# A change to a kernel

A Trainium2 kernel in raw Bass. Each change is traced through the code before it is run; then its result is given, and at the end why.

## The inputs

From the reference program:

~~~python
D_MODEL = 1024
BATCH = 1
SEQ = 512
DEPTH = 1
CHUNK = 64
HEAD_DIM = 64
Q_BLOCK = 128
A_HEADS = 4
A_QK = A_HEADS * 2 * HEAD_DIM
A_WIDTH = A_HEADS * 2 * HEAD_DIM
B_HEADS = 8
B_KV_HEADS = 2
B_WINDOW_CHUNKS = 2
B_WIDTH = B_HEADS * HEAD_DIM
B_KV = B_KV_HEADS * HEAD_DIM
C_HEADS = 8
C_LEFT_CHUNKS = 8
C_WIDTH = C_HEADS * HEAD_DIM
C_MAX_REL = 256
C_REL_SIZE = C_MAX_REL + CHUNK
T5_BUCKETS = 32
T5_MAX_DIST = 128
D_FF = 2816
CONV_W = 3
N_BRANCHES = 3
EPS = 1e-6
NEG_INF = -1e30
IN_SIZES = [A_QK, A_QK, A_WIDTH, B_WIDTH, B_KV, B_KV, C_WIDTH, C_WIDTH, C_WIDTH]
IN_COLS = sum(IN_SIZES)
SPLIT_POINTS = [int(v) for v in np.cumsum(IN_SIZES)[:-1]]
kernel_name = "hybrid_gated_streaming_encoder"
_drawn_inputs = setup_inputs
def setup_inputs(seed: int = 0) -> dict:
    key = jax.random.key(seed)
    ks = jax.random.split(key, 24)
    def nrm(k, shape, scale):
        return jax.random.normal(k, shape, jnp.float32) * scale
    return {
        'x': nrm(ks[0], (BATCH, SEQ, D_MODEL), 1.0),
        'w_in': nrm(ks[1], (DEPTH, D_MODEL, IN_COLS), D_MODEL ** -0.5),
        'lambda_q1': nrm(ks[2], (DEPTH, HEAD_DIM), 0.1),
        'lambda_k1': nrm(ks[3], (DEPTH, HEAD_DIM), 0.1),
        'lambda_q2': nrm(ks[4], (DEPTH, HEAD_DIM), 0.1),
        'lambda_k2': nrm(ks[5], (DEPTH, HEAD_DIM), 0.1),
        'subln_g': 1.0 + nrm(ks[6], (DEPTH, 2 * HEAD_DIM), 0.02),
        't5_table': nrm(ks[7], (T5_BUCKETS, A_HEADS + B_HEADS), 0.5),
        'sinks': nrm(ks[8], (DEPTH, B_HEADS), 0.5),
        'c_rel_table': nrm(ks[9], (DEPTH, C_REL_SIZE, C_HEADS), 0.5),
        'w_proj_a': nrm(ks[10], (DEPTH, A_WIDTH, D_MODEL), A_WIDTH ** -0.5),
        'w_proj_b': nrm(ks[11], (DEPTH, B_WIDTH, D_MODEL), B_WIDTH ** -0.5),
        'w_proj_c': nrm(ks[12], (DEPTH, C_WIDTH, D_MODEL), C_WIDTH ** -0.5),
        'w_gate': nrm(ks[13], (DEPTH, D_MODEL, N_BRANCHES * D_MODEL), D_MODEL ** -0.5),
        'b_gate': nrm(ks[14], (DEPTH, N_BRANCHES * D_MODEL), 0.1),
        'w_out': nrm(ks[15], (DEPTH, D_MODEL, D_MODEL), D_MODEL ** -0.5),
        'g_pre_mix': 1.0 + nrm(ks[16], (DEPTH, D_MODEL), 0.02),
        'g_post_mix': 1.0 + nrm(ks[17], (DEPTH, D_MODEL), 0.02),
        'g_pre_ffn': 1.0 + nrm(ks[18], (DEPTH, D_MODEL), 0.02),
        'g_post_ffn': 1.0 + nrm(ks[19], (DEPTH, D_MODEL), 0.02),
        'w_ffn_up': nrm(ks[20], (DEPTH, D_MODEL, 2 * D_FF), D_MODEL ** -0.5),
        'conv_w': nrm(ks[21], (DEPTH, CONV_W, 2 * D_FF), CONV_W ** -0.5),
        'conv_b': nrm(ks[22], (DEPTH, 2 * D_FF), 0.02),
        'w_ffn_down': nrm(ks[23], (DEPTH, D_FF, D_MODEL), D_FF ** -0.5),
    }
def setup_inputs(seed=0):
    import zlib
    import numpy as np
    out = dict(_drawn_inputs(seed))
    spreads = {}
    factors = {'subln_g': 3.289,
     'sinks': 64.0,
     'g_post_mix': 3.477,
     'g_pre_ffn': 3.493,
     'g_post_ffn': 17.39,
     'conv_b': 3.564}
    for name, (base, spread) in spreads.items():
        noise = np.random.default_rng([zlib.crc32(name.encode()), seed]).standard_normal(out[name].shape)
        drawn = base * np.exp(spread * noise) if base else spread * noise
        out[name] = __import__('jax').numpy.asarray(drawn.astype(out[name].dtype))
    for name, factor in factors.items():
        out[name] = (out[name] * factor).astype(out[name].dtype)
    return out
~~~

## The kernel

This version passes the check below. Parts that the changes do not touch are left out, as marked.

~~~python
import concourse.bass as bass
from concourse import mybir
from contextlib import ExitStack
ALU = mybir.AluOpType
ACT = mybir.ActivationFunctionType
F32 = mybir.dt.float32
F32R = mybir.dt.float32r
P = 128
SEQ, D = 512, 1024
CHUNK = 64
KT = D // P
TT = SEQ // P
FF = 2816
FT = FF // P
A_HEADS, PAIR_HEADS = 4, 8
UNITS = 12
SLOTS = UNITS * TT
RING = 4
SLOT_CUTS = {"A": (0, 5, 11, 17, 24), "C": (0, 5, 10, 16, 24), "B": (0, 6, 11, 17, 24)}
WARM_UP = (28, 16)
EPS, SUB_EPS = 1e-6, 1e-5
LAM_INIT = 0.2
NEG = -1e30
LOWEST = -3.0e38
BIAS_LEN = SEQ - 1 + CHUNK
REL0 = SEQ - 1
DIAG = SEQ - P
QA, KA, VA, QB, KB, VB, QC, KC, VC = 0, 512, 1024, 1536, 2048, 2176, 2304, 2816, 3328
Y_HI, Y_LO = 0, UNITS
QK_PG, V_PG, PT_PG, K_LAST_PG = 24, 34, 38, 42
MIX_HI, MIX_LO = 24, 32
ACT_HI, ACT_LO = 0, FT
EARLY_PG = 16
N_PAGES = 2 * FT
SC_BANK, PT_BANK, O_BANK, G_BANK = 0, 2, 4, 6
P_PAGE, YTOK_PAGE, BIAS_PAGE = 0, 2, 4
T_ATT = 3 * 9 + 3 * 3 + 2
T_MIX = 4 * KT
T_OUT = KT
T_UP = 2 * FT
T_DOWN = FT
B_MIX = T_ATT
B_OUT = B_MIX + T_MIX
B_UP = B_OUT + T_OUT
B_DOWN = B_UP + T_UP
T_ALL = B_DOWN + T_DOWN
def branch(u):
    return "A" if u < 4 else "C" if u < 8 else "B"
def t5_runs(last):
    def bucket(rel):
        n = abs(rel)
        if n < 8:
            b = n
        else:
            b = 8
            while b < 15 and n * n >= 64 * 2 ** (b - 7):
                b += 1
        return b + (16 if rel > 0 else 0)
# ... lines 59 to 65 left out
def attention_gemms():
    tiles, steps = [], {-1: []}
    for kind in "qkv":
        steps[-1] += [(len(tiles), k) for k in range(KT)]
        tiles.append((kind, 0))
    gate = 0
    for u in range(UNITS):
# ... lines 73 to 78 left out
        else:
            mine = [("gate", gate), ("gate", gate + 1)]
        flat = [(len(tiles) + i, k) for i in range(len(mine)) for k in range(KT)]
        tiles += mine
        cuts = SLOT_CUTS[branch(u)] if len(flat) == 3 * KT else [len(flat) * qt // TT for qt in range(TT + 1)]
        for qt in range(TT):
            steps[4 * u + qt] = flat[cuts[qt]:cuts[qt + 1]]
    finish = {t: s for s, st in steps.items() for t, k in st if k == KT - 1}
    return tiles, steps, finish
TILES, STEPS, FINISH = attention_gemms()
QK_TILES = [t for t, (kind, _) in enumerate(TILES) if kind in "qk"]
def split_slot(t):
    return -1 if t < RING else FINISH[t - RING] + 1
def keys_of(u, qt):
    if branch(u) != "B":
        return 0, [(kt, 0, P) for kt in range(qt + 1)]
    if qt == 0:
        return 0, [(0, 0, P)]
    return qt * P - CHUNK, [(qt - 1, CHUNK, CHUNK), (qt, 0, P)]
def bias_index(u, m):
    return u if u < 4 else 4 + 2 * (u - 4) + m
def build_encoder(nc, x, w_in, lambda_q1, lambda_k1, lambda_q2, lambda_k2, subln_g, t5_table, sinks,
                  c_rel_table, w_proj_a, w_proj_b, w_proj_c, w_gate, b_gate, w_out, g_pre_mix,
                  g_post_mix, g_pre_ffn, g_post_ffn, w_ffn_up, conv_w, conv_b, w_ffn_down, out):
    x_rows = x[0].rearrange("(t p) d -> t p d", p=P)
    out_rows = out[0].rearrange("(t p) d -> t p d", p=P)
    win_v = w_in[0].rearrange("(k p) n -> p k n", p=P)
    gate_v = w_gate[0].rearrange("(k p) (c n) -> p k c n", p=P, n=P)
    proj_v = [w[0].rearrange("(k p) (c n) -> p k c n", p=P, n=P) for w in (w_proj_a, w_proj_b, w_proj_c)]
    wout_v = w_out[0].rearrange("(k p) n -> p k n", p=P)
    up_v = w_ffn_up[0].rearrange("(k p) (c n) -> p k c n", p=P, n=P)
    down_v = w_ffn_down[0].rearrange("(k p) n -> p k n", p=P)
    heads_all = A_HEADS + 2 * PAIR_HEADS
    bias_dram = nc.dram_tensor("bias_by_distance", [heads_all, BIAS_LEN], F32, kind="Internal")
    with ExitStack() as ctx:
        def sb(name, shape, dtype=F32):
            return ctx.enter_context(nc.sbuf_tensor(name, shape, dtype))
        def sem(name):
            return ctx.enter_context(nc.semaphore(name))
# ... lines 118 to 122 left out
        pages = sb("pages", [P, N_PAGES, 512], F32R)
# ... lines 124 to 152 left out
        psum = ctx.enter_context(nc.psum_tensor("banks", [P, 8, 512], F32))
# ... lines 154 to 167 left out
        def bank2(t):
            return psum[:, 2 * t:2 * t + 2, :].rearrange("p h n -> p (h n)")
        def turned_tokens(t, done):
            return bank2(TT - 1 - t if done == 0 else t).rearrange("p (k n) -> p k n", n=P)
        def junk(n, t):
            i = 2 * (2 * t + n - 1 if n in (1, 2) else t)
            return pages[:, i:i + 2, :].rearrange("p h n -> p (h n)")
        def split_tile(t):
            if B_UP <= t < B_UP + 2:
                i = EARLY_PG + 4 * (t - B_UP)
                return [pages[:, j:j + 2, :].rearrange("p h n -> p (h n)") for j in (i, i + 2)]
            return whi[:, t % RING, :], wlo[:, t % RING, :]
        def turned_rows(b):
            return psum[:, b, :].rearrange("p (t n) -> p t n", n=P)[:, :, ::-1]
        def tiled(page):
            return page.rearrange("p (t n) -> p t n", n=P)
        def v_page(u, part):
            return V_PG + 2 * ((u if u < 8 else 8) % 2) + part
        def q_page(u, m):
            return QK_PG + 5 * (u % 2) + m
        def q_lo_page(u):
            return QK_PG + 5 * (u % 2) + 2
        def k_page(u, m):
            return QK_PG + 5 * (u % 2) + 3 + m
        def k_shared_page(group, part):
            return (QK_PG + 2, K_LAST_PG)[group] + part
        def proj_bank(g):
            return O_BANK + 1 if g == 2 else G_BANK + g % 2
        def half_rows(m):
            return slice(CHUNK * m, CHUNK * (m + 1))
        x_loaded = [sem(f"x_loaded{t}") for t in range(TT)]
        small_loaded = [sem(f"small_loaded{i}") for i in range(9)]
        raw_loaded = [sem(f"raw_loaded{r}") for r in range(RING)]
        bias_loaded = [sem(f"bias_loaded{r}") for r in range(4)]
        dist_stored = sem("dist_stored")
        h_loaded = sem("h_loaded")
        gains_loaded = sem("gains_loaded")
        gain_ffn_loaded = sem("gain_ffn_loaded")
        stored = sem("stored")
        w_hi_done = sem("w_hi_done")
        w_lo_done = sem("w_lo_done")
        tile_used = sem("tile_used")
        ident_zero = sem("ident_zero")
        ident_done = sem("ident_done")
        mask_done = sem("mask_done")
        mask_b_done = sem("mask_b_done")
        squares = sem("squares")
        mean_done = sem("mean_done")
        rstd_done = sem("rstd_done")
        xs_done = sem("xs_done")
        xs_turned = sem("xs_turned")
        u_hi_done = sem("u_hi_done")
        u_lo_done = sem("u_lo_done")
        tables_turned = sem("tables_turned")
        tables_out = sem("tables_out")
        dist_done = sem("dist_done")
        lam_dots = sem("lam_dots")
        lam_exps = sem("lam_exps")
        lam_done = sem("lam_done")
# ... lines 227 to 245 left out
        y_lo = sem("y_lo")
        pv_done = sem("pv_done")
        y_part = sem("y_part")
        y_out = sem("y_out")
# ... lines 250 to 267 left out
        def norm_count(n, t):
            return (t + 1, 4 + 2 * t + 1, 4 + 2 * t + 2, 12 + t + 1)[n]
        def y_count(u, half):
            return u + 1 if u < 4 else 4 + 2 * (u - 4) + half + 1
        def y_parts(u, half):
            out = []
            for m in range(2):
                src = m if branch(u) == "C" else (u - 8) // 2
                bank = psum[CHUNK * src:CHUNK * (src + 1), O_BANK + half, :].rearrange("p (t m n) -> p t m n", t=2, m=2)
                out.append((bank[:, :, m, ::-1], slice(CHUNK * m, CHUNK * (m + 1)),
                            slice(2 * P * half, 2 * P * (half + 1))))
            return out
        @block.sync
        def _(sp):
            def load_x(t):
                sp.dma_start(x_tok[:, t, :], x_rows[t]).then_inc(x_loaded[t], 16)
# ... lines 284 to 286 left out
            def load_small():
                sp.dma_start(t5_in, t5_table).then_inc(small_loaded[0], 16)
                sp.dma_start(crel_in, c_rel_table[0].rearrange("(a p) h -> p a h", p=64)).then_inc(small_loaded[1], 16)
                sp.dma_start(conv_in[:, 0:3, :], conv_w[0].rearrange("c (j n) -> j c n", n=P)).then_inc(small_loaded[3], 16)
                sp.dma_start(conv_in[:, 3, :], conv_b[0].rearrange("(j n) -> j n", n=P)).then_inc(small_loaded[4], 16)
                sp.dma_start(bgate_in, b_gate[0].rearrange("(j n) -> j n", n=P)).then_inc(small_loaded[5], 16)
                for i, v in enumerate((lambda_q1, lambda_k1, lambda_q2, lambda_k2)):
                    sp.dma_start(lam_in[:, i, :], v[0].partition_broadcast(P)).then_inc(small_loaded[7], 16)
                sp.dma_start(sink[:], sinks[0].partition_broadcast(P)).then_inc(small_loaded[6], 16)
                sp.dma_start(sub_raw[:], subln_g[0].rearrange("(n a) -> n a", a=1)).then_inc(small_loaded[8], 16)
            def load(t, r, dst, src):
                sp.dma_start(dst[0], src[0]).then_inc(raw_loaded[r], 16)
                sp.dma_start(dst[1], src[1]).then_inc(raw_loaded[r], 16)
            def ring_free(t):
                sp.wait_ge(w_hi_done, t - RING + 1)
                sp.wait_ge(w_lo_done, t - RING + 1)
            def by_k(t, r, src, n=KT):
                h = n // 2
                load(t, r, (raw_k[:, r, 0:h, :], raw_k[:, r, h:n, :]), (src[:, 0:h, :], src[:, h:n, :]))
            def by_row(t, r, src):
                load(t, r, (raw[:, r, 0:512], raw[:, r, 512:1024]), (src[:, 0:512], src[:, 512:1024]))
            def load_bias(b, head):
                pg = BIAS_PAGE + b % 4
                j0 = DIAG - CHUNK if head >= 4 and head < 12 else 0
                j1 = DIAG if j0 else 0
                base = head * BIAS_LEN + REL0 - DIAG - (P - 1)
                sp.dma_start(scratch[0:CHUNK, pg, j1:SEQ],
                              bass.AP(bias_dram, base + j1, [[1, CHUNK], [1, SEQ - j1]]))\
                   .then_inc(bias_loaded[b % 4], 16)
                sp.dma_start(scratch[CHUNK:P, pg, j0:DIAG + CHUNK],
                              bass.AP(bias_dram, base + CHUNK + j0, [[1, CHUNK], [1, DIAG + CHUNK - j0]]))\
                   .then_inc(bias_loaded[b % 4], 16)
            def head_of(u, m):
                return u if u < 4 else 12 + 2 * (u - 4) + m if u < 8 else 4 + 2 * (u - 8) + m
            first = {"A": (QA, KA, VA, 0), "C": (QC, KC, VC, 4), "B": (QB, KB, VB, 8)}
            def load_biases(u):
                sp.wait_ge(biased, 2 * TT * (u - 1))
                for m in range(2):
                    load_bias(bias_index(u, m), head_of(u, m))
            bias_before = {}
            for u in range(4, UNITS - 1):
                bias_before[min(t for t in range(2 * RING, T_ATT) if split_slot(t - RING) >= TT * (u - 1))] = u
            for t, (kind, n) in enumerate(TILES):
                if t == 2 * RING:
                    sp.wait_ge(dist_stored, 32)
# ... lines 332 to 345 left out
                else:
                    q, k, v, u0 = first[branch(n)]
                    step = 0 if kind != "q" and branch(n) == "B" else P * (n - u0)
                    col = {"q": q, "k": k, "v": v}[kind] + step
                    by_k(t, t % RING, win_v[:, :, col:col + P])
            load_biases(UNITS - 1)
            with sp.Fori(0, KT // 2, 1) as i:
# ... lines 353 to 385 left out
            for h in range(2):
                sp.wait_ge(h_done, 2 * TT + h)
                c = slice(h * D // 2, (h + 1) * D // 2)
                sp.dma_start(out_rows[TT - 1][:, c], x_tok[:, TT - 1, c]).then_inc(stored, 16)
            sp.wait_ge(stored, 16 * (TT + 1))
        @block.gpsimd
        def _(pool):
            pool.memset(ident[:], 0.0).then_inc(ident_zero, 1)
            pool.memset(minus_half[:], -0.5).then_inc(ident_zero, 1)
            pool.wait_ge(ident_zero, 1)
            pool.affine_select(out=ident[:], in_=ident[:], compare_op=ALU.not_equal, fill=1.0, base=0,
                               pattern=[[-1, P]], channel_multiplier=1).then_inc(ident_done, 1)
            pool.wait_ge(ident_zero, 2)
            def w_lo(t, r):
                pool.wait_ge(w_hi_done, t + 1)
                pool.tensor_tensor(wlo[:, r, :], raw[:, r, :], whi[:, r, :].bitcast(F32),
                                   ALU.subtract).then_inc(w_lo_done, 1)
            def w_lo_early(t):
                pool.wait_ge(w_hi_done, t + 1)
                hi, lo = split_tile(t)
                pool.tensor_tensor(lo, raw[:, t % RING, :], hi.bitcast(F32), ALU.subtract).then_inc(w_lo_done, 1)
            def rstd(n, t):
                c = norm_count(n, t)
                pool.wait_ge(squares, c)
                pool.tensor_scalar(norm_ms[:, n, t:t + 1], norm_ss[:, n, t:t + 1], 1.0 / D, EPS,
                                   ALU.mult, ALU.add).then_inc(mean_done, 1)
                pool.wait_ge(mean_done, c)
                pool.tensor_tensor(norm_rstd[:, n, t:t + 1], norm_ms[:, n, t:t + 1], minus_half[:, 0:1],
                                   ALU.pow).then_inc(rstd_done, 1)
            def head_norm(u):
                pool.wait_ge(head_sq, TT * (u + 1))
                pool.tensor_scalar(head_ms[:, u % 2, :], head_ss[:, u % 2, :], 1.0 / P, SUB_EPS,
                                   ALU.mult, ALU.add).then_inc(head_mean, 1)
                pool.wait_ge(head_mean, u + 1)
                pool.tensor_tensor(head_rstd[:, u % 2, :], head_ms[:, u % 2, :], minus_half[:],
                                   ALU.pow).then_inc(head_rstd_done, 1)
# ... lines 422 to 426 left out
            for t in range(1, RING):
                w_lo(t, t)
            pool.wait_ge(w_lo_done, RING)
            pool.wait_ge(xs_turned, TT)
            pool.memset(scratch[CHUNK:P, BIAS_PAGE:BIAS_PAGE + 4, DIAG + CHUNK:SEQ], NEG).then_inc(mask_done, 1)
            pool.wait_ge(mask_done, 1)
            for s in range(SLOTS):
                u, qt = divmod(s, TT)
                for t in range(T_ATT + RING):
                    if split_slot(t) == s and t >= RING:
                        w_lo(t, t % RING)
                if qt == 1 and 1 <= u <= 4:
                    head_norm(u - 1)
                if s in (TT * 7, TT * 8):
                    h = s // TT - 7
                    pool.wait_ge(biased, 2 * s)
                    pool.wait_ge(w_lo_done, sum(split_slot(t) <= s for t in range(T_ATT + RING)))
                    pool.memset(scratch[0:CHUNK, BIAS_PAGE + 2 * h:BIAS_PAGE + 2 * h + 2, DIAG - CHUNK:DIAG], NEG)\
                        .then_inc(mask_b_done, 1)
                    pool.wait_ge(mask_b_done, h + 1)
            for t in range(RING):
                if split_slot(T_ATT + t) == SLOTS:
                    w_lo(T_ATT + t, (T_ATT + t) % RING)
            with pool.Fori(0, (B_UP - B_MIX - RING) // 4, 1) as i:
                for j in range(4):
                    w_lo(i * 4 + (B_MIX + RING + j), (B_MIX + RING + j) % RING)
# ... lines 453 to 481 left out
        def _(act):
            def w_hi(t, r, n):
                act.wait_ge(raw_loaded[r], 32 * (n + 1))
                act.copy(whi[:, r, :], raw[:, r, :]).then_inc(w_hi_done, 1)
            def w_hi_at(t):
                if t >= RING:
                    act.wait_ge(tile_used, t - RING + 1)
                w_hi(t, t % RING, t // RING)
            def square(n, t, src, width=D):
                act.activation(junk(n, t)[:, 0:width], src, ACT.Square, accum_out=norm_ss[:, n, t:t + 1]).then_inc(squares, 1)
            def u_high(t, done):
                act.wait_ge(xs_turned, done + t + 1)
                act.copy(u_hi[:, :, t * P:(t + 1) * P], turned_tokens(t, done)).then_inc(u_hi_done, 1)
# ... lines 495 to 510 left out
            def proj_out(g):
# ... lines 512 to 514 left out
                if kind == "q":
                    if n >= 2:
                        act.wait_ge(scores, 2 * TT * (n - 1))
                    for m in range(2):
                        for to in ((0, 1) if n < 8 else (0,)):
                            last = act.mul(tiled(pages[half_rows(to), q_page(n, m), :]),
                                           turned_rows(proj_bank(g))[half_rows(m)], 0.125)
                    last.then_inc(proj_act, 1)
# ... lines 523 to 549 left out
            def probs_high(s):
# ... lines 551 to 554 left out
                if s >= 1:
                    act.wait_ge(pv_done, s)
                if branch(u) != "B":
                    n = P * len(blocks)
# ... lines 559 to 565 left out
            def y_high_a(u):
                act.wait_ge(y_turned, u + 1)
                act.wait_ge(lam_done, 3)
                act.activation(tiled(pages[:, Y_HI + u, :]), turned_rows(PT_BANK), ACT.Copy,
                               scale=sub_col[:]).then_inc(y_hi, 1)
            def y_high(s):
                u, qt = divmod(s, TT)
                act.wait_ge(pv_done, s + 1)
                for src, rows, to in y_parts(u, qt // 2):
                    last = act.copy(pages[rows, Y_HI + u, to].rearrange("p (t n) -> p t n", t=2), src)
                last.then_inc(y_hi, 1)
            for s in range(SLOTS):
# ... lines 578 to 594 left out
                if qt == 0 and u <= 8:
                    act.wait_ge(v_turned, u + 1)
                    if u >= 2:
                        act.wait_ge(pv_done, TT * (u - 1))
                    act.copy(pages[:, v_page(u, 0), :], psum[:, PT_BANK, :]).then_inc(v_hi, 1)
                for t in split_now[1:]:
# ... lines 601 to 628 left out
            def ds(v):
                return slice(v, v + 1) if isinstance(v, int) else bass.ds(v, 1)
# ... lines 631 to 647 left out
            def sq_out(t):
                if t < TT - 1:
                    act.wait_ge(wout_done, t + 1)
                else:
                    act.wait_ge(tile_used, B_OUT + KT)
                square(1, t, bank2(t))
            def sq_h(t):
                act.wait_ge(h_done, t + 1)
                square(2, t, x_tok[:, t, :])
# ... lines 657 to 707 left out
        @block.vector
        def _(dve):
            sub = ALU.subtract
            def xs(n, t, dst):
                dve.wait_ge(rstd_done, norm_count(n, t))
                dve.scalar_tensor_tensor(out=dst, in0=x_tok[:, t, :], scalar=norm_rstd[:, n, t:t + 1],
                                         in1=g_pre, op0=ALU.mult, op1=ALU.mult).then_inc(xs_done, 1)
            def u_low(t, done):
                dve.wait_ge(u_hi_done, done + t + 1)
                cols_t = slice(t * P, (t + 1) * P)
                dve.tensor_tensor(u_lo[:, :, cols_t], turned_tokens(t, done),
                                  u_hi[:, :, cols_t].bitcast(F32), sub).then_inc(u_lo_done, 1)
            dve.wait_ge(small_loaded[2], 16)
            for h in range(2):
                for t in (2 * h, 2 * h + 1):
                    xs(0, t, x_tok[:, t, :])
                for t in (2 * h, 2 * h + 1):
                    u_low(t, 0)
            def tables():
                dve.wait_ge(tables_turned, 1)
                dve.tensor_copy(tab_ab[:], psum[0:12, O_BANK, 0:32]).then_inc(tables_out, 1)
                dve.tensor_copy(cols[:], psum[:, O_BANK, 32:232]).then_inc(tables_out, 1)
                dve.tensor_copy(dist_c[:, REL0 - 256:BIAS_LEN], psum[0:8, O_BANK + 1, 0:BIAS_LEN - REL0 + 256])\
                   .then_inc(tables_out, 1)
                dve.wait_ge(small_loaded[7], 64)
# ... lines 733 to 735 left out
                dve.wait_ge(tables_out, 3)
                for lo, hi, b in t5_runs(CHUNK - 1):
                    last = dve.tensor_copy(dist_ab[:, REL0 + lo:REL0 + hi + 1],
                                           tab_ab[:, b:b + 1].to_broadcast([12, hi - lo + 1]))
                last.then_inc(dist_done, 1)
                dve.tensor_copy(dist_c[:, 0:REL0 - 256],
# ... lines 742 to 748 left out
                dve.wait_ge(small_loaded[6], 16)
                dve.wait_ge(lam_done, 3)
                dve.wait_ge(mask_done, 1)
            def proj_low(g):
                kind, n = TILES[g]
                src = psum[:, proj_bank(g), :]
                if kind not in "qk":
                    return
                dve.wait_ge(proj_act, g + 1)
                if kind == "q":
                    for m in range(2):
                        if n < 8:
                            hi, lo = pages[half_rows(m), q_page(n, m), :], pages[half_rows(m), q_lo_page(n), :]
                        else:
                            hi, lo = (pages[half_rows(part), q_page(n, m), :] for part in range(2))
                        last = dve.scalar_tensor_tensor(out=tiled(lo), in0=turned_rows(proj_bank(g))[half_rows(m)],
                                                        scalar=0.125, in1=tiled(hi.bitcast(F32)), op0=ALU.mult,
                                                        op1=sub)
                elif n < 8:
                    for m in range(2):
                        last = dve.tensor_tensor(pages[half_rows(1 - m), k_page(n, m), :], src[half_rows(m)],
                                                 pages[half_rows(m), k_page(n, m), :].bitcast(F32), sub)
                else:
                    for g2 in range(2):
                        for to in range(2):
                            last = dve.tensor_tensor(pages[half_rows(to), k_shared_page(g2, 1), :], src[half_rows(g2)],
                                                     pages[half_rows(to), k_shared_page(g2, 0), :].bitcast(F32), sub)
                last.then_inc(proj_lo, 1)
            tables()
            for g in range(3):
                proj_low(g)
            def probs_low(s):
                u, qt = divmod(s, TT)
                maps = 1 if branch(u) == "A" else 2
                _, blocks = keys_of(u, qt)
                dve.wait_ge(probs_hi, s + 1)
                if branch(u) != "B":
                    n = P * len(blocks)
                    dve.tensor_tensor(pages[:, PT_PG + 2:PT_PG + 2 + maps, 0:n], psum[:, PT_BANK:PT_BANK + maps, 0:n],
                                      pages[:, PT_PG:PT_PG + maps, 0:n].bitcast(F32), sub).then_inc(probs_lo, 1)
                else:
                    for b, (_, p0, nk) in enumerate(blocks):
                        c = slice(b * P, (b + 1) * P)
                        last = dve.tensor_tensor(pages[p0:p0 + nk, PT_PG + 2:PT_PG + 4, c],
                                                 psum[0:nk, PT_BANK:PT_BANK + 2, c],
                                                 pages[p0:p0 + nk, PT_PG:PT_PG + 2, c].bitcast(F32), sub)
                    last.then_inc(probs_lo, 1)
            def y_low_a(u):
                dve.wait_ge(y_hi, u + 1)
                hi, lo = tiled(pages[:, Y_HI + u, :].bitcast(F32)), tiled(pages[:, Y_LO + u, :])
                dve.scalar_tensor_tensor(out=lo, in0=turned_rows(PT_BANK), scalar=sub_col[:],
                                         in1=hi, op0=ALU.mult, op1=sub).then_inc(y_lo, 1)
            def y_low(s):
                u, qt = divmod(s, TT)
                dve.wait_ge(y_hi, y_count(u, qt // 2))
                for src, rows, to in y_parts(u, qt // 2):
                    hi, lo = (pages[rows, page + u, to].rearrange("p (t n) -> p t n", t=2) for page in (Y_HI, Y_LO))
                    last = dve.tensor_tensor(lo, src, hi.bitcast(F32), sub)
                last.then_inc(y_lo, 1)
            def y_tok(s):
                u, qt = divmod(s, TT)
                dst = scratch[:, YTOK_PAGE + u % 2, qt * P:(qt + 1) * P]
                by_v_hi, by_v_lo = psum[:, O_BANK + s % 2, 0:P], psum[:, O_BANK + s % 2, P:2 * P]
                dve.wait_ge(pv_done, s + 1)
                if u >= 2:
                    dve.wait_ge(y_turned, u - 1)
# ... lines 815 to 822 left out
            def softmax_in(s):
                u, qt = divmod(s, TT)
                k0, blocks = keys_of(u, qt)
                n = sum(b[2] for b in blocks)
                j0 = k0 - qt * P + DIAG
                if s >= 1:
                    dve.wait_ge(probs_turned, s)
# ... lines 830 to 886 left out
            def projection_low_at_once(g):
                return TILES[g][0] == "q" and TILES[g][1] <= 8
# ... lines 889 to 911 left out
                def used(c):
                    return first + c + 1 if i is None else i * 8 + (first + c + 1)
# ... lines 914 to 933 left out
            def scale(n, t, dst):
                dve.wait_ge(squares, norm_count(n, t))
                dve.tensor_tensor(dst, bank2(t), g_post, ALU.mult).then_inc(scaled, 1)
            def residual(n, t, src, count, parts=1):
                dve.wait_ge(scaled, count)
                dve.wait_ge(rstd_done, norm_count(n, t))
                for i in range(parts):
                    c = slice(i * D // parts, (i + 1) * D // parts)
                    dve.scalar_tensor_tensor(out=x_tok[:, t, c], in0=src[:, c], scalar=norm_rstd[:, n, t:t + 1],
                                             in1=x_tok[:, t, c], op0=ALU.mult, op1=ALU.add).then_inc(h_done, 1)
            def xs_ffn(t):
                if 1 <= t < TT - 1:
                    dve.wait_ge(xs_turned, TT + t)
                xs(2, t, xs_ffn_page[t])
            def scale_out(t):
                if t >= 1:
                    dve.wait_ge(h_done, t)
                scale(1, t, tmp)
# ... lines 952 to 992 left out
            for t in range(TT):
# ... lines 994 to 997 left out
                else:
                    for h in range(2):
                        dve.wait_ge(squares, norm_count(3, t) + h)
                        half = slice(512 * h, 512 * (h + 1))
                        dve.tensor_tensor(page[:, half], psum[:, 2 * t + h, :], g_post[:, half], ALU.mult)\
                           .then_inc(scaled, 1)
                    residual(3, t, page, TT + t + 2, 2)
        @block.tensor
        def _(pe):
            def triple(out, lhs_hi, lhs_lo, rhs_hi, rhs_lo, start, stop):
                pe.matmul(out, lhs_hi, rhs_hi, start=start, stop=False)
                pe.matmul(out, lhs_hi, rhs_lo, start=False, stop=False)
                return pe.matmul(out, lhs_lo, rhs_hi, start=False, stop=stop)
            def turn_tables():
                for i in (0, 1, 3, 4, 5):
                    pe.wait_ge(small_loaded[i], 16)
                pe.transpose(psum[0:12, O_BANK, 0:32], t5_in, ident[0:32, 0:32])
                for c in range(4):
                    pe.transpose(psum[:, O_BANK, 32 + 44 * c:76 + 44 * c], conv_in[:, c, :], ident[0:44, 0:44])
                pe.transpose(psum[:, O_BANK, 208:232], bgate_in, ident[0:24, 0:24])
                for a in range(5):
                    last = pe.transpose(psum[0:8, O_BANK + 1, 64 * a:64 * a + 64], crel_in[:, a, :], ident[0:64, 0:64])
                last.then_inc(tables_turned, 1)
            def turn_tokens(t, done, src):
                pe.wait_ge(xs_done, done + t + 1)
                for k in range(KT):
                    last = pe.transpose(turned_tokens(t, done)[:, k, :], src[:, k * P:(k + 1) * P], ident[:])
                last.then_inc(xs_turned, 1)
            pe.wait_ge(ident_done, 1)
            def keep_clock_up(turns):
                for _ in range(turns):
                    pe.transpose(psum[:, 0, 0:P], ident[:], ident[:])
# ... lines 1030 to 1033 left out
            def bank_free(g):
                if g == 2:
                    pe.wait_ge(tables_out, 3)
                else:
                    kind = TILES[g - 2][0]
                    pe.wait_ge(proj_act, g - 1)
                    if kind in "qk":
                        pe.wait_ge(proj_lo, QK_TILES.index(g - 2) + 1)
            def gemm_steps(steps):
                for g, k in steps:
                    r = g % RING
                    if k == 0:
                        pe.wait_ge(w_lo_done, g + 1)
                        bank_free(g)
                    mm = triple(psum[:, proj_bank(g), :], whi_k[:, r, k, :], wlo_k[:, r, k, :],
                                u_hi[:, k, :], u_lo[:, k, :], k == 0, k == KT - 1)
                    if k == KT - 1:
                        mm.then_inc(tile_used, 1)
            def qk(s):
                u, qt = divmod(s, TT)
                k0, blocks = keys_of(u, qt)
                n = sum(b[2] for b in blocks)
                if qt == 0:
                    g = max(g for g in QK_TILES if TILES[g] in (("q", u), ("k", u)))
                    pe.wait_ge(proj_lo, QK_TILES.index(g) + 1)
                if s >= 1:
                    pe.wait_ge(biased, 2 * s)
                for m in range(2):
                    cq, ck = slice(qt * P, (qt + 1) * P), slice(k0, k0 + n)
                    if branch(u) != "B":
                        rows = half_rows(m)
                        pairs = ((pages[:, q_page(u, m), cq], pages[:, k_page(u, m), ck]),
                                 (pages[rows, q_lo_page(u), cq], pages[rows, k_page(u, m), ck]))
                    else:
                        pairs = [(pages[:, q_page(u, m), cq], pages[:, k_shared_page((u - 8) // 2, part), ck])
                                 for part in range(2)]
                    pe.matmul(psum[:, SC_BANK + m, 0:n], pairs[0][0], pairs[0][1], start=True, stop=False)
                    pe.matmul(psum[:, SC_BANK + m, 0:n], pairs[1][0], pairs[1][1], start=False, stop=True)\
                      .then_inc(scores, 1)
            def turn_v(u):
                pe.wait_ge(proj_act, [g for g, x in enumerate(TILES) if x == ("v", u)][0] + 1)
                if u >= 1:
                    pe.wait_ge(probs_lo, 4 * u)
                for t in range(TT):
                    last = pe.transpose(psum[:, PT_BANK, t * P:(t + 1) * P], v_feat[:, t * P:(t + 1) * P], ident[:])
                last.then_inc(v_turned, 1)
            def turn_y(u, s):
                pe.wait_ge(probs_lo, s)
                pe.wait_ge(head_normed, u + 1)
                for t in range(TT):
                    last = pe.transpose(psum[:, PT_BANK, t * P:(t + 1) * P],
                                        scratch[:, YTOK_PAGE + u % 2, t * P:(t + 1) * P], ident[:])
                last.then_inc(y_turned, 1)
            def pv(s):
                u, qt = divmod(s, TT)
                _, blocks = keys_of(u, qt)
                pe.wait_ge(probs_lo, s + 1)
                if qt == 0 and u <= 8:
                    pe.wait_ge(v_lo, u + 1)
                vh, vl = v_page(u, 0), v_page(u, 1)
                if branch(u) == "A":
                    if s >= 2:
                        pe.wait_ge(y_out, s - 1)
                elif u == 4:
                    pe.wait_ge(y_out, 4 * TT)
                elif qt % 2 == 0:
                    pe.wait_ge(y_lo, y_count(u - 1, qt // 2))
                for b, (kt, p0, nk) in enumerate(blocks):
                    rows = slice(p0, p0 + nk)
                    pc = slice(b * P, (b + 1) * P)
                    v_hi_b, v_lo_b = (pages[rows, pg, kt * P:(kt + 1) * P] for pg in (vh, vl))
                    if branch(u) == "A":
                        last_b = b == len(blocks) - 1
                        pe.matmul(psum[:, O_BANK + s % 2, 0:2 * P], pages[rows, PT_PG, pc],
                                  pages[rows, vh:vh + 2, kt * P:(kt + 1) * P], start=b == 0, stop=False)
                        mm = pe.matmul(psum[:, O_BANK + s % 2, 0:P], pages[rows, PT_PG + 2, pc], v_hi_b,
                                       start=False, stop=last_b)
                    else:
                        mm = triple(psum[:, O_BANK + qt // 2, 2 * P * (qt % 2):2 * P * (qt % 2 + 1)],
                                    v_hi_b, v_lo_b, pages[rows, PT_PG:PT_PG + 2, pc],
                                    pages[rows, PT_PG + 2:PT_PG + 4, pc], b == 0, b == len(blocks) - 1)
                mm.then_inc(pv_done, 1)
            def turn_probs(s):
                u, qt = divmod(s, TT)
                _, blocks = keys_of(u, qt)
                maps = 1 if branch(u) == "A" else 2
                pe.wait_ge(probs_ready, s + 1)
                if s >= 1:
                    pe.wait_ge(probs_lo, s)
                if qt == 0 and u <= 8:
                    pe.wait_ge(v_lo, u + 1)
                if qt == 2 and 1 <= u <= 4:
                    pe.wait_ge(y_lo, u)
                for m in range(maps):
                    col = 0
                    for b, (_, _, nk) in enumerate(blocks):
                        last = pe.transpose(psum[0:nk, PT_BANK + m, b * P:(b + 1) * P],
                                            scratch[:, P_PAGE + m, col:col + nk], ident[:])
                        col += nk
                last.then_inc(probs_turned, 1)
            for h in range(2):
                pe.wait_ge(u_lo_done, 2 * h + 2)
                half = slice(2 * P * h, 2 * P * (h + 1))
                for g in range(2):
                    pe.wait_ge(w_lo_done, g + 1)
                    for k in range(KT):
                        mm = triple(psum[:, proj_bank(g), half], whi_k[:, g, k, :], wlo_k[:, g, k, :],
                                    u_hi[:, k, half], u_lo[:, k, half], k == 0, k == KT - 1)
                        if (h, g, k) == (0, 1, 1):
                            turn_tables()
                    if h == 1:
                        mm.then_inc(tile_used, 1)
                    elif g == 0:
                        for t in (2, 3):
                            turn_tokens(t, 0, x_tok[:, t, :])
            gemm_steps(STEPS[-1][2 * KT:])
            def gate_product(first, c, bank):
                for k in range(KT):
                    mm = triple(psum[:, bank + c, :], whi_k[:, (first + c) % RING, k, :],
                                wlo_k[:, (first + c) % RING, k, :], u_hi[:, k, :], u_lo[:, k, :],
                                k == 0, k == KT - 1)
                mm.then_inc(tile_used, 1)
            qk(0)
            for s in range(SLOTS):
                u, qt = divmod(s, TT)
                gemm_steps(STEPS[s])
                if qt == 0 and u <= 8:
                    turn_v(u)
                if qt == 2 and 1 <= u <= 4:
                    turn_y(u - 1, s)
                if s >= 1:
                    pv(s - 1)
                if s + 1 < SLOTS:
                    qk(s + 1)
                    turn_probs(s)
            pe.wait_ge(biased, 2 * SLOTS)
            pe.wait_ge(w_lo_done, B_MIX + 1)
            gate_product(B_MIX, 0, 0)
            turn_probs(SLOTS - 1)
            pe.wait_ge(w_lo_done, B_MIX + 2)
            gate_product(B_MIX, 1, 0)
            pv(SLOTS - 1)
            def mix_unit(m, i, j):
                first = B_MIX + 4 * j
                bank = 4 * j
                if i is None:
                    if j == 1:
                        pe.wait_ge(y_lo, y_count(UNITS - 1, 1))
                        pe.wait_ge(proj_act, T_ATT)
                else:
                    pe.wait_ge(gated, m * 5 - 5)
                def w_ready(c):
                    pe.wait_ge(w_lo_done, first + c + 1 if i is None else i * 8 + (first + c + 1))
                for c in range(2):
                    if i is not None or j == 1:
                        w_ready(c)
                        gate_product(first, c, bank)
                for c, branches in ((2, (0, 1)), (3, (2,))):
                    r = (first + c) % RING
                    w_ready(c)
                    if i is None:
                        pe.wait_ge(y_lo, y_count(UNITS - 1, 1) if c == 3 else y_count(8, 0) - 1)
                    for h, br in enumerate(branches):
                        if br == 2:
                            pe.wait_ge(gates_ready, m * 3 + 3)
                        for k in range(4):
                            pg = 4 * br + k
                            mm = triple(psum[:, bank + (2 + h if br < 2 else 0), :],
                                        whi_k[:, r, 4 * h + k, :], wlo_k[:, r, 4 * h + k, :],
                                        pages[:, Y_HI + pg, :], pages[:, Y_LO + pg, :], k == 0, k == 3)
                    mm.then_inc(tile_used, 1)
            for j in range(2):
                mix_unit(j, None, j)
# ... lines 1207 to 1209 left out
            def out_step(k, t, half):
                r = (B_OUT + k) % RING
                cols_t = slice(t * P, (t + 1) * P)
                return triple(psum[:, 2 * t + half, :], pages[:, MIX_HI + k, cols_t], pages[:, MIX_LO + k, cols_t],
                              whi[:, r, 512 * half:512 * half + 512], wlo[:, r, 512 * half:512 * half + 512],
                              k == 0, k == KT - 1)
            for k in range(RING):
                pe.wait_ge(w_lo_done, B_OUT + k + 1)
                for t in range(TT):
                    if k == 0 and t == 0:
# ... lines 1220 to 1223 left out
                    for half in range(2):
                        mm = out_step(k, t, half)
                mm.then_inc(tile_used, 1)
            pe.wait_ge(mix_lo, KT)
            for t in range(TT):
                for k in range(RING, KT):
                    pe.wait_ge(w_lo_done, B_OUT + k + 1)
                    for half in range(2):
                        mm = out_step(k, t, half)
                        if t < TT - 1 and k == KT - 1 and half == 1:
                            mm.then_inc(wout_done, 1)
                    if t == TT - 1:
                        mm.then_inc(tile_used, 1)
                    if t >= 2 and k == RING + 1:
                        turn_tokens(t - 2, TT, xs_ffn_page[t - 2])
            def ffn_unit(f, i, j):
                first = B_UP + 2 * j
                if i is not None:
                    pe.wait_ge(conv, f * 5 - 6)
                for c in range(2):
                    r = (first + c) % RING
                    pe.wait_ge(w_lo_done, first + c + 1 if i is None else i * 4 + (first + c + 1))
                    for k in range(KT):
                        mm = triple(psum[:, 2 * j + c, :], whi_k[:, r, k, :], wlo_k[:, r, k, :],
                                    u_hi[:, k, :], u_lo[:, k, :], k == 0, k == KT - 1)
                    mm.then_inc(tile_used, 1)
            def up_half(c, h):
                pe.wait_ge(w_lo_done, B_UP + c + 1)
                half = slice(2 * P * h, 2 * P * (h + 1))
                w_hi_t, w_lo_t = (w.rearrange("p (k n) -> p k n", n=P) for w in split_tile(B_UP + c))
                for k in range(KT):
                    mm = triple(psum[:, c, half], w_hi_t[:, k, :], w_lo_t[:, k, :],
                                u_hi[:, k, half], u_lo[:, k, half], k == 0, k == KT - 1)
                if h == 1:
                    mm.then_inc(tile_used, 1)
            pe.wait_ge(u_lo_done, TT + 2)
            for c in range(RING):
# ... lines 1261 to 1269 left out
            def down_step(k, t, half):
                r = (B_DOWN + k) % RING
                cols_t = slice(t * P, (t + 1) * P)
                return triple(psum[:, 2 * t + half, :], pages[:, ACT_HI + k, cols_t], pages[:, ACT_LO + k, cols_t],
                              whi[:, r, 512 * half:512 * half + 512], wlo[:, r, 512 * half:512 * half + 512],
                              k == 0, k == FT - 1)
            for k in range(FT - RING):
                pe.wait_ge(w_lo_done, B_DOWN + k + 1)
                pe.wait_ge(act_lo, k + 1)
                for t in (2, 3, 0, 1):
                    if k == 0 and t == 0:
                        pe.wait_ge(conv, 5 * FT - 1)
                    for half in range(2):
                        mm = down_step(k, t, half)
                mm.then_inc(tile_used, 1)
            pe.wait_ge(act_lo, FT)
            for t in range(TT - 1):
                for k in range(FT - RING, FT):
                    pe.wait_ge(w_lo_done, B_DOWN + k + 1)
                    for half in range(2):
                        mm = down_step(k, t, half)
                mm.then_inc(down_done, 1)
            for half in range(2):
                for k in range(FT - RING, FT):
                    mm = down_step(k, TT - 1, half)
                    if half == 1:
                        mm.then_inc(tile_used, 1)
                if half == 0:
                    mm.then_inc(down_done, 1)
_INS = ['x', 'w_in', 'lambda_q1', 'lambda_k1', 'lambda_q2', 'lambda_k2', 'subln_g', 't5_table', 'sinks',
        'c_rel_table', 'w_proj_a', 'w_proj_b', 'w_proj_c', 'w_gate', 'b_gate', 'w_out', 'g_pre_mix',
        'g_post_mix', 'g_pre_ffn', 'g_post_ffn', 'w_ffn_up', 'conv_w', 'conv_b', 'w_ffn_down']
_OUTS = [((1, 512, 1024), 'float32')]
def kernel(**inputs):
# ... lines 1304 to 1309 left out
    for name in _INS:
        a = _np.ascontiguousarray(inputs[name])
        arrays[f"in_{name}_dram"] = a
        args.append(nc.dram_tensor(f"in_{name}_dram", a.shape, _mybir.dt.from_np(a.dtype), kind="ExternalInput").ap())
    for i, (shape, dtype) in enumerate(_OUTS):
        dt = _mybir.dt.from_np(_np.dtype(dtype))
        args.append(nc.dram_tensor(f"out_{i}_dram", shape, dt, kind="ExternalOutput").ap())
# ... lines 1317 to 1321 left out
~~~

## The check

Each version is built for the chip and then run in the instruction-level simulator with its race detector on. The run must end, and the outputs must be finite and agree with the reference within bounds. A version can fail by a data race, a semaphore race, a deadlock, NaN or inf, wrong values, a read of memory that it has not written, or a refusal by the build. The simulator fills memory that was never written with NaN and refuses most reads of bytes that still belong to an earlier tile.

## Change 1, to the kernel above

~~~diff
--- before.py
+++ after.py
@@ -28,6 +28,7 @@
 QA, KA, VA, QB, KB, VB, QC, KC, VC = 0, 512, 1024, 1536, 2048, 2176, 2304, 2816, 3328
 Y_HI, Y_LO = 0, UNITS
 QK_PG, V_PG, PT_PG, K_LAST_PG = 24, 34, 38, 42
+Q_LO_PG = Y_HI + 10
 MIX_HI, MIX_LO = 24, 32
 ACT_HI, ACT_LO = 0, FT
 EARLY_PG = 16
@@ -94,7 +95,7 @@
         return 0, [(kt, 0, P) for kt in range(qt + 1)]
     if qt == 0:
         return 0, [(0, 0, P)]
-    return qt * P - CHUNK, [(qt - 1, CHUNK, CHUNK), (qt, 0, P)]
+    return qt * P - CHUNK, [(qt, 0, P), (qt - 1, CHUNK, CHUNK)]
 def bias_index(u, m):
     return u if u < 4 else 4 + 2 * (u - 4) + m
 def build_encoder(nc, x, w_in, lambda_q1, lambda_k1, lambda_q2, lambda_k2, subln_g, t5_table, sinks,
@@ -185,8 +186,8 @@
             return V_PG + 2 * ((u if u < 8 else 8) % 2) + part
         def q_page(u, m):
             return QK_PG + 5 * (u % 2) + m
-        def q_lo_page(u):
-            return QK_PG + 5 * (u % 2) + 2
+        def q_lo_page(u, m):
+            return QK_PG + 5 * (u % 2) + 2 if m == 0 else Q_LO_PG + u % 2
         def k_page(u, m):
             return QK_PG + 5 * (u % 2) + 3 + m
         def k_shared_page(group, part):
@@ -211,6 +212,8 @@
         ident_done = sem("ident_done")
         mask_done = sem("mask_done")
         mask_b_done = sem("mask_b_done")
+        q_lo_cleared = sem("q_lo_cleared")
+        probs_cleared = sem("probs_cleared")
         squares = sem("squares")
         mean_done = sem("mean_done")
         rstd_done = sem("rstd_done")
@@ -395,6 +398,8 @@
             pool.wait_ge(ident_zero, 1)
             pool.affine_select(out=ident[:], in_=ident[:], compare_op=ALU.not_equal, fill=1.0, base=0,
                                pattern=[[-1, P]], channel_multiplier=1).then_inc(ident_done, 1)
+            pool.memset(pages[CHUNK:P, QK_PG + 2:QK_PG + 8:5, :], 0.0).then_inc(q_lo_cleared, 1)
+            pool.memset(pages[0:CHUNK, Q_LO_PG:Q_LO_PG + 2, :], 0.0).then_inc(q_lo_cleared, 1)
             pool.wait_ge(ident_zero, 2)
             def w_lo(t, r):
                 pool.wait_ge(w_hi_done, t + 1)
@@ -437,6 +442,9 @@
                         w_lo(t, t % RING)
                 if qt == 1 and 1 <= u <= 4:
                     head_norm(u - 1)
+                if s == TT * 8 + 1:
+                    pool.wait_ge(pv_done, TT * 8)
+                    pool.memset(pages[0:CHUNK, PT_PG:PT_PG + 4, P:2 * P], 0.0).then_inc(probs_cleared, 1)
                 if s in (TT * 7, TT * 8):
                     h = s // TT - 7
                     pool.wait_ge(biased, 2 * s)
@@ -758,7 +766,7 @@
                 if kind == "q":
                     for m in range(2):
                         if n < 8:
-                            hi, lo = pages[half_rows(m), q_page(n, m), :], pages[half_rows(m), q_lo_page(n), :]
+                            hi, lo = pages[half_rows(m), q_page(n, m), :], pages[half_rows(m), q_lo_page(n, m), :]
                         else:
                             hi, lo = (pages[half_rows(part), q_page(n, m), :] for part in range(2))
                         last = dve.scalar_tensor_tensor(out=tiled(lo), in0=turned_rows(proj_bank(g))[half_rows(m)],
@@ -1061,9 +1069,8 @@
                 for m in range(2):
                     cq, ck = slice(qt * P, (qt + 1) * P), slice(k0, k0 + n)
                     if branch(u) != "B":
-                        rows = half_rows(m)
-                        pairs = ((pages[:, q_page(u, m), cq], pages[:, k_page(u, m), ck]),
-                                 (pages[rows, q_lo_page(u), cq], pages[rows, k_page(u, m), ck]))
+                        pairs = [(pages[:, pg, cq], pages[:, k_page(u, m), ck])
+                                 for pg in (q_page(u, m), q_lo_page(u, m))]
                     else:
                         pairs = [(pages[:, q_page(u, m), cq], pages[:, k_shared_page((u - 8) // 2, part), ck])
                                  for part in range(2)]
@@ -1098,24 +1105,25 @@
                     pe.wait_ge(y_out, 4 * TT)
                 elif qt % 2 == 0:
                     pe.wait_ge(y_lo, y_count(u - 1, qt // 2))
-                for b, (kt, p0, nk) in enumerate(blocks):
-                    rows = slice(p0, p0 + nk)
+                if s == 4 * 8 + 1:
+                    pe.wait_ge(probs_cleared, 1)
+                for b, (kt, _, _) in enumerate(blocks):
                     pc = slice(b * P, (b + 1) * P)
-                    v_hi_b, v_lo_b = (pages[rows, pg, kt * P:(kt + 1) * P] for pg in (vh, vl))
+                    v_hi_b, v_lo_b = (pages[:, pg, kt * P:(kt + 1) * P] for pg in (vh, vl))
                     if branch(u) == "A":
                         last_b = b == len(blocks) - 1
-                        pe.matmul(psum[:, O_BANK + s % 2, 0:2 * P], pages[rows, PT_PG, pc],
-                                  pages[rows, vh:vh + 2, kt * P:(kt + 1) * P], start=b == 0, stop=False)
-                        mm = pe.matmul(psum[:, O_BANK + s % 2, 0:P], pages[rows, PT_PG + 2, pc], v_hi_b,
+                        pe.matmul(psum[:, O_BANK + s % 2, 0:2 * P], pages[:, PT_PG, pc],
+                                  pages[:, vh:vh + 2, kt * P:(kt + 1) * P], start=b == 0, stop=False)
+                        mm = pe.matmul(psum[:, O_BANK + s % 2, 0:P], pages[:, PT_PG + 2, pc], v_hi_b,
                                        start=False, stop=last_b)
                     else:
                         mm = triple(psum[:, O_BANK + qt // 2, 2 * P * (qt % 2):2 * P * (qt % 2 + 1)],
-                                    v_hi_b, v_lo_b, pages[rows, PT_PG:PT_PG + 2, pc],
-                                    pages[rows, PT_PG + 2:PT_PG + 4, pc], b == 0, b == len(blocks) - 1)
+                                    v_hi_b, v_lo_b, pages[:, PT_PG:PT_PG + 2, pc],
+                                    pages[:, PT_PG + 2:PT_PG + 4, pc], b == 0, b == len(blocks) - 1)
                 mm.then_inc(pv_done, 1)
             def turn_probs(s):
                 u, qt = divmod(s, TT)
-                _, blocks = keys_of(u, qt)
+                k0, blocks = keys_of(u, qt)
                 maps = 1 if branch(u) == "A" else 2
                 pe.wait_ge(probs_ready, s + 1)
                 if s >= 1:
@@ -1125,11 +1133,10 @@
                 if qt == 2 and 1 <= u <= 4:
                     pe.wait_ge(y_lo, u)
                 for m in range(maps):
-                    col = 0
-                    for b, (_, _, nk) in enumerate(blocks):
+                    for b, (kt, p0, nk) in enumerate(blocks):
+                        col = kt * P + p0 - k0
                         last = pe.transpose(psum[0:nk, PT_BANK + m, b * P:(b + 1) * P],
                                             scratch[:, P_PAGE + m, col:col + nk], ident[:])
-                        col += nk
                 last.then_inc(probs_turned, 1)
             for h in range(2):
                 pe.wait_ge(u_lo_done, 2 * h + 2)
@@ -1153,6 +1160,7 @@
                                 wlo_k[:, (first + c) % RING, k, :], u_hi[:, k, :], u_lo[:, k, :],
                                 k == 0, k == KT - 1)
                 mm.then_inc(tile_used, 1)
+            pe.wait_ge(q_lo_cleared, 2)
             qk(0)
             for s in range(SLOTS):
                 u, qt = divmod(s, TT)
~~~

### Trace

1. The diff, hunk by hunk.
   - `Q_LO_PG = Y_HI + 10`: names pages 10 and 11.
   - `keys_of`: branch B with qt ≥ 1 lists the full block first, then the half block.
   - `q_lo_page(u, m)`: page 26 or 31 for m = 0, page 10 or 11 for m = 1.
   - Two new semaphores, `q_lo_cleared` and `probs_cleared`.
   - GpSimd: two memsets of `pages` after the `affine_select`, and one at s = 33 behind `pv_done >= 32`.
   - `proj_low`: q low halves go to the new pages.
   - `qk`: the second matmul contracts over all 128 rows.
   - `pv`: all operands take all 128 rows, with a wait on `probs_cleared` at s = 33.
   - `turn_probs`: `col = kt * P + p0 - k0`.
   - PE waits `q_lo_cleared >= 2` before `qk(0)`.

2. Page map. Y_HI is 0..11, Y_LO 12..23, the QK pages 24..33, V 34..37, PT 38..41, K_LAST 42..43. Pages 10 and 11 otherwise belong to the Y output of units 10 and 11. The early square junk for n = 0 uses `i = 2 * t`, pages 0..7. `EARLY_PG` is 16..23. The printed lines show no early user of pages 10 and 11. The definitions of `t5_in`, `conv_in`, `lam_in` and `v_feat` are left out, so aliasing there cannot be checked.

3. Which bytes are zeroed? `QK_PG + 2:QK_PG + 8:5` is 26:32:5, so pages 26 and 31, rows 64..127. The second memset takes pages 10 and 11, rows 0..63. `proj_low` with m = 0 writes rows 0..63 of 26 or 31; with m = 1 it writes rows 64..127 of 10 or 11. The halves are disjoint, so no order between memset and DVE is needed, and each page is fully written before its first read.

4. Arithmetic of the second score matmul. For u = 0, m = 0: page 26 holds q_lo in rows 0..63 and zero in 64..127; k page 27 holds k_hi in rows 0..63 and k_lo in 64..127. The result is q_lo·k_hi + 0·k_lo, as before. For m = 1: page 10 has q_lo in rows 64..127, page 28 has k_hi there and finite k_lo in rows 0..63. The value is unchanged. `half_rows(1 - m)` of `k_page` is written before `proj_lo` rises, and the first matmul already reads all its rows.

5. Reuse of the q_lo pages. Can q_lo of unit 2 overwrite page 10 while `qk` of unit 0 reads it? ACT waits `scores >= 2 * TT * (n - 1)` = 8 before q of n = 2, and DVE waits `proj_act`. Eight score increments are the four slots of unit 0. For n = 7 the wait is 48, covering units 0..5. Page 10 is next written by `y_high` of unit 10 behind `pv_done >= 42` or more. PE issued every unit-6 score matmul far earlier, and matmuls complete in program order. The pool memset is ordered too, since PE waited for 2 before `qk(0)`.

6. Page 26 is also `k_shared_page(0, 0)`. The zeros there are overwritten by K of unit 8, after the last reader, unit 6. The ACT wait for k is in left-out lines of `proj_out`; the old second matmul read the same page in its m = 0 and m = 1 products, and the new one reads it only for m = 0, so nothing later than before is read. Page 31 serves units 1, 3, 5, 7 and keeps its zeros. B queries use pages 24, 25, 29, 30 only.

7. `q_lo_cleared` gets two increments, both from GpSimd, and the only wait is for the total of 2. No partial value is waited on. The memsets hang only on `ident_zero >= 1`, so PE's wait is met without anything PE does after it.

8. Column order in B. Slot 33 (u = 8, qt = 1): k0 = 64, blocks (1, 0, 128) and (0, 64, 64), n = 192. Block 0: col = 128 + 0 - 64 = 64, width 128. Block 1: col = 0 + 64 - 64 = 0, width 64. Scores stay in key order from k0. At qt = 3, k0 = 320: block 0 col = 64, block 1 col = 256 + 64 - 320 = 0. For qt = 0, col = 0. For A and C, k0 = 0 and p0 = 0, so col = 128·kt as formerly accumulated. `softmax_in` takes `n` as a sum, which order does not change.

9. Transposes write `psum[0:128, .., 0:128]` and `psum[0:64, .., 128:256]`. `probs_low` subtracts block 1 into rows 64..127, columns 128..255 of pages 40 and 41. The B arm of `probs_high` is left out; its partner's loop follows `blocks`, so the order carries through.

10. Zeros for PV. Rows 0..63, columns 128..255, pages 38..41 are zeroed. Before that they hold C probabilities from slot 31. The memset waits `pv_done >= 32`, so `pv(31)` has read them, itself behind `probs_lo >= 32`. Slot 32 has one block and touches columns 0..127 only. Slot 33 writes rows 64..127 of columns 128..255. No write overlaps the memset on the visible lines. Had the old block order stayed, qt = 0 would have filled the zero rows at each unit; the reversal keeps them clean through slot 47.

11. PV values at slot 33: block 0 is V tile 1 with all rows; block 1 is V tile 0, with probability rows 0..63 zero and 64..127 live. V pages are wholly written. `start` falls on b = 0 and `stop` on b = 1. Both matmuls cover the same output columns, so accumulation follows the Trainium skill's PSUM page: the first clears and overwrites, later ones add. For A and C, p0 = 0 and nk = 128 made `rows` the full range already.

12. Does the new GpSimd wait close a cycle? In pool iteration 33, `w_lo` for tiles with `split_slot == 33` precede it. Then `pv_done >= 32` needs `pv(31)`, issued in PE iteration 32 after `gemm_steps(STEPS[32])` and `turn_v(8)`. Those use tiles whose pool work stands earlier in the queue. PE waits `probs_cleared` in `pv(33)`, at iteration 34, while the pool's needs end at iteration 32. The mask memset of s = 32 waits `biased >= 64`, also met by slots 0..31. `pv(33)` is the first reader of the half block, and later ones follow it on the same queue.

13. Legality. The memsets are SBUF, F32R, 64 partitions starting at 64 or 0; the stepped page slice is an ordinary free-dimension step. Contraction over 128 rows is within the array. GpSimd already writes F32R tiles in `w_lo_early`; the Trainium skill does not say how memset treats that dtype.

14. After the loop, MIX_LO covers pages 32..39, but mixed units reaching page 38 come after `pv(47)`; the memset is ordered before `pv(33)`, so nothing new trails into that phase.

15. Weighing. No fault was found on the visible lines. The riskiest access is the probability memset at s = 33, closed by `pool.wait_ge(pv_done, TT * 8)` before it and `pe.wait_ge(probs_cleared, 1)` after it. What remains is a hidden alias of pages 10 and 11, or a builder rule about an F32R memset. The forecast is a pass.

Verdict before the run: it passes the check (chance of passing: 85 in 100).

### Result

The version was refused by the build.

~~~text
AssertionError: memset: ap has dtype dt.float32r, which MEMSET cannot write (the compiler back end fails NEFF generation with NCC_IXCG864, an ISA check); memset a float32 bitcast of the access pattern instead, ap.bitcast(dt.float32), which fills it with the constant's float32 bits (a float32r matmul truncates the low 12 mantissa bits of whatever the tile holds)
  line 1325, in kernel: build_encoder(nc, *args)
  line 394, in build_encoder: @block.gpsimd
  line 401, in _: pool.memset(pages[CHUNK:P, QK_PG + 2:QK_PG + 8:5, :], 0.0).then_inc(q_lo_cleared, 1)
~~~

## Trying a fix

The message refuses the memset at line 401 because its access pattern has dtype float32r, which MEMSET cannot write; step 13 noted that dtype and step 15 left it as a risk. `pages` is declared `sb("pages", [P, N_PAGES, 512], F32R)`, and a slice keeps that dtype. The change added three such memsets: pages 26 and 31, pages 10 and 11, and the probability columns at `s == TT * 8 + 1`. The build stopped at the first, so the other two were not reached. A repair can supply float32 views of the same bytes with the zero fill and the semaphores kept. Casting each memset's output does this; retyping `pages` would alter its matmul operands. Zero has the same bits in both views, and truncating its low mantissa bits leaves it zero.

~~~diff
--- before.py
+++ after.py
@@ -399,6 +399,6 @@
             pool.affine_select(out=ident[:], in_=ident[:], compare_op=ALU.not_equal, fill=1.0, base=0,
                                pattern=[[-1, P]], channel_multiplier=1).then_inc(ident_done, 1)
-            pool.memset(pages[CHUNK:P, QK_PG + 2:QK_PG + 8:5, :], 0.0).then_inc(q_lo_cleared, 1)
-            pool.memset(pages[0:CHUNK, Q_LO_PG:Q_LO_PG + 2, :], 0.0).then_inc(q_lo_cleared, 1)
+            pool.memset(pages[CHUNK:P, QK_PG + 2:QK_PG + 8:5, :].bitcast(F32), 0.0).then_inc(q_lo_cleared, 1)
+            pool.memset(pages[0:CHUNK, Q_LO_PG:Q_LO_PG + 2, :].bitcast(F32), 0.0).then_inc(q_lo_cleared, 1)
             pool.wait_ge(ident_zero, 2)
             def w_lo(t, r):
@@ -445,5 +445,5 @@
                 if s == TT * 8 + 1:
                     pool.wait_ge(pv_done, TT * 8)
-                    pool.memset(pages[0:CHUNK, PT_PG:PT_PG + 4, P:2 * P], 0.0).then_inc(probs_cleared, 1)
+                    pool.memset(pages[0:CHUNK, PT_PG:PT_PG + 4, P:2 * P].bitcast(F32), 0.0).then_inc(probs_cleared, 1)
                 if s in (TT * 7, TT * 8):
                     h = s // TT - 7
~~~

All three new memsets now write through float32 views of unchanged bytes, so the dtype refusal should go. The views have the same element size and shape, and `q_lo_cleared` still reaches 2 and `probs_cleared` 1. The refusal came before any simulation, so a race or wrong values could still show, most likely through a left-out alias of pages 10 and 11 or the hidden B arm of `probs_high`. The printed orderings favour a pass. Chance of passing: 84 in 100.

The patched version failed with a data race.

~~~text
RaceCondition: Serialization hazard (Pool instruction with Q7 core 4 writing SBUF partitions 64-79 then Pool instruction with Q7 core 0 writing SBUF partitions 64-79): the earlier instruction is Pool instruction #8 and engine Pool is only synchronized with Pool instructions through #5 when the current instruction issues; two Q7 cores both reading, or both writing, the same 16 SBUF partitions at the same time can corrupt data and hang the Pool engine (seen on trn2 hardware). Make the Pool engine wait for the earlier instruction's completion before it issues the current one.
Earlier instruction:
I-581 :  PL TensorScalarAffineSelect out=[dt.float32@ident_set:[[128, 128], [1, 128]]] in=[R[Pool_val_1065353216_582], dt.float32@ident_set:[[128, 128], [1, 128]]] base=0 pattern=[[-1, 128]] channel_multiplier=1 compare_op=AluOpType.not_equal fill_value=nan  update:S[ident_done]++1
[cut]
~~~

### A second try, on top of the first

The dtype refusal is gone; a race that it hid now shows. The earlier instruction is the `affine_select`, Pool instruction #8, where core 4 writes partitions 64-79. The current instruction is cut, but a write of 64-79 by core 0 fits `pool.memset(pages[CHUNK:P, ...])`: cores are counted from its start partition, 64. Only `ident_zero >= 1` was awaited, and program order does not hold the cores together. The `minus_half` memset is exposed likewise, and the first full-height Pool instruction after the memset can meet it the other way round. A repair can fence this memset on both sides: `ident_zero >= 2` and `ident_done >= 1` before, `q_lo_cleared >= 2` after. The other two memsets start at partition 0, where cores 0 to 3 keep the same rows as in full-height instructions.

~~~diff
--- before.py
+++ after.py
@@ -399,7 +399,9 @@
             pool.affine_select(out=ident[:], in_=ident[:], compare_op=ALU.not_equal, fill=1.0, base=0,
                                pattern=[[-1, P]], channel_multiplier=1).then_inc(ident_done, 1)
+            pool.wait_ge(ident_zero, 2)
+            pool.wait_ge(ident_done, 1)
             pool.memset(pages[CHUNK:P, QK_PG + 2:QK_PG + 8:5, :].bitcast(F32), 0.0).then_inc(q_lo_cleared, 1)
             pool.memset(pages[0:CHUNK, Q_LO_PG:Q_LO_PG + 2, :].bitcast(F32), 0.0).then_inc(q_lo_cleared, 1)
-            pool.wait_ge(ident_zero, 2)
+            pool.wait_ge(q_lo_cleared, 2)
             def w_lo(t, r):
                 pool.wait_ge(w_hi_done, t + 1)
~~~

The shifted memset now issues after all three earlier Pool writes have completed, and nothing later on Pool issues before both page memsets have. The added waits rest only on earlier Pool instructions, so they close no cycle, and each awaits its semaphore's full count. A race elsewhere may have been hidden by this one: an early alias of pages 10 and 11, or the left-out B arm of `probs_high`. Those remain less likely than a pass. Chance of passing: 82 in 100.

The patched version passed the check.

The run confirms the patch as a whole: the three float32 views and the fence together pass the check, though the patched version was not run on a chip. It cures both faults. The first try was wrong that the printed orderings favoured a pass: the printed Pool code had no completion wait between the `affine_select` and the memset at partition 64. No run tested the added waits one by one. Pool gives up overlapping both page memsets with its neighbouring instructions.

## Why change 1 failed

Two rules decide the case. The first is the build's: MEMSET cannot write a float32r access pattern. It concerns only the operand's dtype; the memsets printed before the change cleared `ident`, `minus_half` and `scratch`, never `pages`.

The second belongs to the Pool engine. Its Q7 cores are counted from the operand's start partition, so an instruction that starts at partition 64 gives rows to other cores than one that starts at 0. By the Trainium skill's page on the GPSIMD engine, consecutive Pool instructions are no barrier between cores. The message names the hazard: two cores that both read, or both write, the same 16 partitions at the same time. Two Pool instructions that give such rows to different cores therefore need a completion wait or an explicit drain between them, even when the tensors differ.

The kernel already fenced its one printed memset of that kind: `scratch[CHUNK:P, ...]` stands behind `pool.wait_ge(w_lo_done, RING)` and is followed by `pool.wait_ge(mask_done, 1)`. The change put its own at partition 64 without either fence.

On a chip. The build refuses this version, so no program exists and nothing reaches a chip.

The trace in hindsight. Step 13 went wrong twice. It raised the dtype question but met it only with "GpSimd already writes F32R tiles in `w_lo_early`". That line is a `pool.tensor_tensor`, a different instruction, so it shows nothing about MEMSET. Step 15 kept "a builder rule about an F32R memset" only as a remainder beneath a forecast of 85. The memsets printed before the change gave no precedent for `pages`, which was enough to lower the odds.

The same step wrote "64 partitions starting at 64 or 0" and did not ask which cores that offset selects. Steps 3 and 7 weighed the early memsets against DVE and PE, but no step weighed them against the Pool instructions on either side. The fence around the `scratch[CHUNK:P, ...]` memset was a printed sign that such an offset needs order.

Step 2 said that pages 10 and 11 otherwise belong to the Y output of units 10 and 11. `junk(2, 2)` and the `ACT_HI` pages use them later as well, which plays no part in these faults.

These counts hold: pages 26 and 31 from `26:32:5` in step 3, the score waits of 8 and 48 in step 5, the transpose columns 64 and 0 in step 8, and `pv_done >= 32` met by `pv(31)` in step 12. The patched version keeps that layout, the block order and both PE waits.

To carry over. When a change adds a memset, read the declared dtype of its target: a memset must not write a float32r access pattern, and on a float32r tile a float32 view, as `.bitcast(F32)` gives, is accepted. Another instruction that writes the same dtype, such as `tensor_tensor`, is no evidence that memset may. On Pool, read the start partition too: where it gives rows to other cores than an earlier or later Pool instruction does, and both read or both write those rows, put a completion wait between the two.
